# A change to a kernel

A Trainium2 kernel in raw Bass. Each change is traced through the code before it is run; then its result is given, and at the end why.

## The inputs

From the reference program:

~~~python
D_MODEL = 2048
BATCH = 1
SEQ = 256
DEPTH = 1
HEAD_DIM = 64
MIX_WIDTH = D_MODEL
SWA_WIDTH = 3 * MIX_WIDTH // 8
SWA_HEADS = SWA_WIDTH // HEAD_DIM
SWA_KV_HEADS = SWA_HEADS // 3
SWA_GROUP = SWA_HEADS // SWA_KV_HEADS
WINDOW = 128
SWA_BLOCK = 128
REL_BUCKETS = 32
REL_MAX_DIST = 128
GLA_WIDTH = 3 * MIX_WIDTH // 8
GLA_HEADS = 4
GLA_DV = GLA_WIDTH // GLA_HEADS
GLA_DK = GLA_DV // 2
GLA_LOWRANK = 16
GLA_CHUNK = 64
GATE_NORMALIZER = 16.0
GATE_LOG_MIN = -1.0
SB_WIDTH = MIX_WIDTH - SWA_WIDTH - GLA_WIDTH
SB_HEADS = SB_WIDTH // HEAD_DIM
SB_BLOCK = 128
D_FF = 4 * D_MODEL
RMS_EPS = 1e-6
NEG_INF = -1e30
PROJ_SIZES = (
    SWA_WIDTH, SWA_KV_HEADS * HEAD_DIM, SWA_KV_HEADS * HEAD_DIM,
    GLA_HEADS * GLA_DK, GLA_HEADS * GLA_DK, GLA_WIDTH, GLA_WIDTH, GLA_LOWRANK,
    SB_WIDTH, SB_WIDTH, SB_WIDTH,
)
PROJ_WIDTH = sum(PROJ_SIZES)
HEAD_DIM_2 = 128
N_Q_HEADS = 8
N_KV_HEADS = 2
GQA_GROUP = N_Q_HEADS // N_KV_HEADS
ATTN_WIDTH = N_Q_HEADS * HEAD_DIM_2
def setup_inputs(seed=0):
    out = dict(first_inputs(seed))
    for name, value in second_inputs(seed + 1).items():
        if name != "x":
            out[name + "_2"] = value
    return out
def setup_inputs(seed=0):
    import zlib
    import numpy as np
    out = dict(_drawn_inputs(seed))
    spreads = {}
    factors = {'swa_sinks': 4.109,
     'gla_gate_b': 4.218,
     'gla_norm': 3.739,
     'sb_out_norm': 2.838,
     'rel_bias_table_2': 8.0,
     'b_ada_2': 2.762,
     'pre_norm_g_2': 8.0,
     'post_norm_g_2': 8.0,
     'attn_sink_2': 8.0,
     'pool_scale_2': 8.0,
     'b_merge_2': 39.248,
     'swa_out_norm': 2.961}
    for name, (base, spread) in spreads.items():
        noise = np.random.default_rng([zlib.crc32(name.encode()), seed]).standard_normal(out[name].shape)
        drawn = base * np.exp(spread * noise) if base else spread * noise
        out[name] = __import__('jax').numpy.asarray(drawn.astype(out[name].dtype))
    for name, factor in factors.items():
        out[name] = (out[name] * factor).astype(out[name].dtype)
    return out
~~~

## The kernel

This version passes the check below. Parts that the changes do not touch are left out, as marked.

~~~python
import math
from contextlib import ExitStack
import numpy as np
import concourse.bass as bass
from concourse import mybir
from concourse.alu_op_type import AluOpType as ALU
P = 128
D_MODEL = 2048
TOK = 256
NT = TOK // P
KC = D_MODEL // P
NW = 512
D_FF = 4 * D_MODEL
EPS = 1e-6
NEG = -1e30
HD = 64
SWA_HEADS, SWA_KV, SWA_GROUP, SWA_W = 12, 4, 3, 768
GLA_HEADS, GLA_DK, GLA_DV, GLA_RANK, GLA_CHUNK = 4, 96, 192, 16, 64
SB_HEADS, SB_W = 8, 512
Q_HEADS2, KV_HEADS2, HD2 = 8, 2, 128
POOL_SIZES = (2, 4, 8, 16)
PGW = 256
PAD = max(POOL_SIZES) // 2
BUCKETS = 32
WINDOW = 128
TAB = 512
BUCKET_ROWS = BUCKETS + 1
RAW, SPLIT, AHEAD = 8, 4, 3
SUB = 2
WARM_UP = (2, 3, 4)
ADA_W = 3 * D_MODEL // 4
V_MIX, V_MLP, V_PRE, V_GAIN, V_C, V_POOL, V_FIN, V_MER, V_COLS = 0, 16, 32, 48, 64, 80, 88, 104, 136
C_ID, C_TRI, C_REV, C_SUFFIX, C_STRICT, C_NEG, C_ONES, C_CHUNK = range(8)
# ... lines 34 to 41 left out
    def buckets(n, exact, span):
        f = np.float32
        ratio = np.log(np.maximum(n, 1).astype(f) / f(exact)).astype(f) / f(math.log(WINDOW / exact))
        large = exact + (ratio * f(span - exact)).astype(np.int32)
        return np.where(n < exact, n, np.minimum(large, span - 1))
# ... lines 47 to 49 left out
    half = BUCKETS // 2
    both = np.where(-dist > 0, half, 0) + buckets(np.abs(dist), half // 2, half)
    both = np.where(np.abs(dist) <= WINDOW, both, BUCKETS)
# ... lines 53 to 61 left out
SWA_END = SWA_W + 2 * SWA_KV * HD
BLR_AT = SWA_END + 2 * GLA_HEADS * GLA_DK + 2 * GLA_HEADS * GLA_DV
SB_AT = BLR_AT + GLA_RANK
TAIL_AT = SWA_END + 4 * NW
ALL = tuple(range(KC // SUB))
IN_COLS = [(0, NW), (NW, NW), (2 * NW, SWA_END - 2 * NW),
# ... lines 68 to 72 left out
def straight_subs():
    def block(w, col, n, pairs, lhs, bank, first=True, last=True, turned=0):
        return [(w, P * SUB * p, col, n, lhs, SUB * p, bank, first and k == 0, last and k == len(pairs) - 1, turned)
                for k, p in enumerate(pairs)]
    first = []
# ... lines 78 to 93 left out
STRAIGHT = straight_subs()
QUARTERS = 4
MLP_SUBS, MERGE_SUBS = 8 * len(ALL), 3 * len(ALL)
PHASE = {}
_at = 0
for _name, _n, _turns in (("P1", len(STRAIGHT["P1"]), None), ("P2", MLP_SUBS, QUARTERS),
                          ("P3", len(STRAIGHT["P3"]), None), ("P4", MERGE_SUBS, QUARTERS),
                          ("P5", len(STRAIGHT["P5"]), None)):
    PHASE[_name] = (_at, _n, _turns)
    _at += _n * (_turns or 1)
SUBS = _at
OUT_AT = 8 * len(IN_COLS)
STAGES = []
def stage(phase, slot, name, P=0, A=0, D=0, G=0):
    STAGES.append((phase, slot, name, dict(P=P, A=A, D=D, G=G)))
stage("P1", -1, "x_T0", P=2, A=2, D=2)
for _k in range(1, 4):
    stage("P1", 2 * _k - 2, f"x_T{_k}", P=2, A=2, D=2)
stage("P1", 5, "bias_tab", P=1, A=1)
# ... lines 113 to 170 left out
for _n, _s in enumerate((100, 103, 111, 119)):
# ... lines 172 to 180 left out
for _n in range(4):
# ... lines 182 to 219 left out
stage("P3", 71, "inb8", A=1)
stage("P3", 71, "yp1", A=1, D=2)
stage("P4", 7, "gate_a", A=1)
stage("P4", 15, "gate_p", A=1)
stage("P4", 19, "br_a", D=1)
stage("P4", 23, "br_p", A=1, D=3)
for _n in range(4):
    stage("P5", 8 * _n + 7, f"o{_n}", A=2, D=1 if _n < 3 else 3)
stage("P5", 31, "fin", D=8, G=1)
def counts():
    total = dict(P=0, A=0, D=0, G=0)
    base, turn, by_slot = {}, {}, {}
    for phase, (_, _, turns) in PHASE.items():
        begin = dict(total)
        for ph, slot, name, steps in STAGES:
            if ph == phase:
                base[name] = (phase, dict(total), steps)
                by_slot.setdefault((phase, slot), []).append(name)
                for e in total:
                    total[e] += steps[e]
        turn[phase] = {e: total[e] - begin[e] if turns else 0 for e in total}
        if turns:
            for e in total:
                total[e] = begin[e] + turns * turn[phase][e]
    return base, turn, by_slot
BASE, TURN, BY_SLOT = counts()
assert [s[:2] for s in STAGES] == sorted([s[:2] for s in STAGES]), "stages in the order of their slots"
def step(e, name, k, turn=None):
    phase, before_, steps = BASE[name]
    assert 0 <= k <= steps[e], (e, name, k)
    n = before_[e] + k
    return n if turn is None else turn * TURN[phase][e] + n
def done(e, name, turn=None):
    return step(e, name, BASE[name][2][e], turn)
def program(nc, t, out):
    f32, f32r = mybir.dt.float32, mybir.dt.float32r
    ACT = mybir.ActivationFunctionType
    AX = mybir.AxisListType
    ctx = ExitStack()
    with ctx:
        def sem(name):
            return ctx.enter_context(nc.semaphore(name))
        KB = 1024
        base = (nc.sbuf_base + 31) // 32 * 32
        room = nc.sbuf_usable_end - base
        ctx.enter_context(nc.sbuf_tensor("fence", [P, room // 4 - 16], f32))
        def put(name, at, shape, dt=f32):
            size = (4 * int(np.prod(shape[1:])) + 31) // 32 * 32
            assert at + size <= room - 64, (name, at, size, room)
            return nc.alloc_sbuf_tensor_at(name, shape, dt, offset=base + at), at + size
# ... lines 270 to 273 left out
        X_AT = at
# ... lines 275 to 278 left out
        stat, at = put("stat", at, [P, 96])
        small, at = put("small", at, [P, 96])
        half, at = put("minus_half", at, [P, 8])
# ... lines 282 to 286 left out
        AR = at
        Y_AT = (room - 64 - 32 * KB) // 32 * 32
# ... lines 289 to 295 left out
        HT_AT = at
        heads_T, at = put("heads_T", HT_AT, [HD, 16, TOK])
        PR_AT = at
# ... lines 299 to 305 left out
        GW = GLA_HEADS * GLA_DK
        GV = GLA_HEADS * GLA_DV
# ... lines 308 to 327 left out
        row, at = put("gate_row", at - 4 * D_MODEL, [P, D_MODEL])
# ... lines 329 to 352 left out
        o_sb, _ = put("o_sb", AR, [P, NT, D_MODEL])
        sq, _ = put("sq", X_AT, [P, NT, NW])
        G = ctx.enter_context(nc.psum_tensor("G", [P, 2, NT, NW], f32))
        S = ctx.enter_context(nc.psum_tensor("S", [P, 4, NW], f32))
        mod_row = nc.dram_tensor("mod_scratch", (2 * D_MODEL,), f32, kind="Internal").ap()
        scratch = nc.dram_tensor("bias_scratch", (SWA_HEADS + Q_HEADS2, TAB), f32, kind="Internal").ap()
        ident = mats[:, C_ID, :]
        OPER = {"X": (x_hi, x_lo), "Y": (y_hi, y_lo), "M": (m_hi, m_lo)}
# ... lines 361 to 363 left out
        used = sem("used")
        pe_side, act_side, dve_side, pool_side = (sem(n) for n in ("pe_side", "act_side", "dve_side", "pool_side"))
        SIDE = dict(P=pe_side, A=act_side, D=dve_side, G=pool_side)
# ... lines 367 to 375 left out
        out_done = sem("out_done")
        zeros_ready = sem("zeros_ready")
        def enter(eng, name, turn=None):
            phase, before_, _ = BASE[name]
            for e in "PADG":
                if before_[e]:
                    n = before_[e]
                    eng.wait_ge(SIDE[e], n if turn is None else turn * TURN[phase][e] + n)
        def walk(eng, main, stages, ahead, first):
            for phase, (at0, n, turns) in PHASE.items():
                for name in BY_SLOT.get((phase, -1), []):
                    stages(name, None)
                if at0 == 0:
                    for s in range(first):
                        main(s, None, s)
                if turns is None:
                    for s in range(n):
                        if at0 + s + ahead < SUBS:
                            main(at0 + s + ahead, None, at0 + s + ahead)
                        for name in BY_SLOT.get((phase, s), []):
                            stages(name, None)
                else:
                    with eng.Fori(0, turns) as i:
                        for s in range(n):
                            main(at0 + s + ahead, (i, n), s + ahead, phase, i, s)
                            for name in BY_SLOT.get((phase, s), []):
                                stages(name, i)
        def count(s, loop, k=0):
            return s + k if loop is None else loop[0] * loop[1] + s + k
        def x_chunks(name):
            k = int(name[-1])
            return list(range(4 * k, 4 * k + 4))
        def mix_chunks(name):
            return {"0": [0, 1, 2, 3, 4, 5, 12, 13], "1": [14, 15], "2": list(range(6, 12))}[name[-1]]
        def last_chunks(name):
            k = int(name[-1])
            return list(range(8)) if k == 0 else [2 * k + 6, 2 * k + 7]
        def chunked(tile):
            return tile[:, :, :].rearrange("p a (c q) -> p (a c) q", q=TOK)
        block = ctx.enter_context(nc.Block())
        def width(s):
            a0, n0, _ = PHASE["P1"]
            return STRAIGHT["P1"][s][3] if s < a0 + n0 else NW
        @block.sync
        def _(sp):
            def load(s, loop, w, row0, col, n):
                if s >= RAW:
                    sp.wait_ge(lo_ready, count(s, loop, 1 - RAW))
                k = s % RAW
                sp.dma_start(raw[:, k, :, 0:n], w[row0:row0 + P * SUB, col].rearrange("(c p) n -> p c n", p=P)
                             ).then_inc(raw_in[k], 16)
            def load_dyn(s, loop, w, row0, col):
                sp.wait_ge(lo_ready, count(s, loop, 1 - RAW))
                k = s % RAW
                sp.dma_start(raw[:, k, :, :], w[row0, col].rearrange("(c p) n -> p c n", p=P)
                             ).then_inc(raw_in[k], 16)
            def load_x(k):
                sp.dma_start(x[:, :, NW * k:NW * (k + 1)], t["x"][:, NW * k:NW * (k + 1)]
                             .rearrange("(t p) n -> p t n", p=P)).then_inc(x_in[k], 16)
            def straight(phase):
                at0 = PHASE[phase][0]
                for s, (w, row0, col, n, *_r) in enumerate(STRAIGHT[phase]):
                    if phase == "P1" and s in (1, 3, 5):
                        load_x((s + 1) // 2)
                    load(at0 + s, None, t[w], row0, slice(col, col + n), n)
            sp.dma_start(mats[:, C_ID, :], t["mats"][:, C_ID, :]).then_inc(ident_in, 16)
            load_x(0)
            sp.dma_start(vecs[:, :], t["vecs"]).then_inc(vecs_in, 16)
            straight("P1")
            at0, n, turns = PHASE["P2"]
            with sp.Fori(0, turns) as i:
                for s in range(n):
                    b, p = s // 8, s % 8
                    if b < 4:
                        load_dyn(at0 + s, (i, n), t["w_mlp_in"], slice(P * SUB * p, P * SUB * (p + 1)),
                                 bass.ds(i * D_MODEL + NW * b, NW))
                    else:
                        load_dyn(at0 + s, (i, n), t["w_mlp_out"], bass.ds(i * D_MODEL + P * SUB * p, P * SUB),
                                 slice(NW * (b - 4), NW * (b - 3)))
                    if s % 4 == 3:
                        v = s // 4
                        sp.wait_ge(ada_free, i * 32 + 2 * v + 2)
                        sp.dma_start(ada_w[:, v % 2, :], t["w_ada_2"][P * v:P * (v + 1), bass.ds(i * ADA_W, ADA_W)]).then_inc(ada_in[v % 2], 16)
            straight("P3")
            at0, n, turns = PHASE["P4"]
            with sp.Fori(0, turns) as i:
                for s in range(n):
                    if s < 16:
                        w, p, extra = t["w_merge_2"], s % 8, D_MODEL * (s // 8)
                    else:
                        w, p, extra = t["w_branch_attn_2" if s < 20 else "w_branch_pool_2"], s % 4, 0
                    load_dyn(at0 + s, (i, n), w, slice(P * SUB * p, P * SUB * (p + 1)), bass.ds(i * NW + extra, NW))
            straight("P5")
            for k in range(8):
                sp.wait_ge(dve_side, step("D", "fin", k + 1))
                tt, c = k % 2, slice(NW * (k // 2), NW * (k // 2 + 1))
                sp.dma_start(out[P * tt:P * (tt + 1), c], o_sb[:, tt, c]).then_inc(out_done, 16)
            sp.wait_ge(out_done, 128)
        @block.tensor
        def _(pe):
            def swap(out_, in_):
                return nc.tensor.transpose(out_, in_, ident)
            def gemm(s, loop, slot, row_, turned=0):
                lhs, c0, bank, n, first, last = row_
                pe.wait_ge(lo_ready, count(s, loop, 1))
                hi, lo = OPER[lhs]
                if turned:
                    for c in range(SUB):
                        for j in range(turned):
                            cut = slice(P * j, P * (j + 1))
                            for k, (w, a) in enumerate(((w_hi, hi), (w_hi, lo), (w_lo, hi))):
                                ins = nc.tensor.matmul(G[:, bank, j // 2, TOK * (j % 2):TOK * (j % 2 + 1)],
                                                       w[:, s % SPLIT, c, cut], a[:, c0 + c, :],
                                                       start=first and c == 0 and k == 0 and j % 2 == 0,
                                                       stop=last and c == SUB - 1 and k == 2, skip_group_check=True)
                        for tt in range(NT if turned < NW // P else 0):
                            for k, (a, w) in enumerate(((hi, w_hi), (hi, w_lo), (lo, w_hi))):
                                ins = nc.tensor.matmul(G[:, bank, 1, TOK * tt:TOK * (tt + 1)],
                                                       a[:, c0 + c, P * tt:P * (tt + 1)],
                                                       w[:, s % SPLIT, c, P * turned:NW],
                                                       start=first and c == 0 and k == 0 and tt == 0,
                                                       stop=last and c == SUB - 1 and k == 2, skip_group_check=True)
                    ins.then_inc(used, 1)
                    return
                for c in range(SUB):
                    for tt in range(NT):
                        tok = slice(P * tt, P * (tt + 1))
                        for k, (a, w) in enumerate(((hi, w_hi), (hi, w_lo), (lo, w_hi))):
                            ins = nc.tensor.matmul(G[:, bank, tt, 0:n], a[:, c0 + c, tok], w[:, s % SPLIT, c, 0:n],
                                                   start=first and c == 0 and k == 0,
                                                   stop=last and c == SUB - 1 and k == 2)
                ins.then_inc(used, 1)
            def warm_up(n):
                for _ in range(n):
                    nc.tensor.matmul(S[:, 3, :], soft[:, 0:P], soft[:, 0:NW], start=True, stop=True)
            waits = {}
            def need(phase, s, e, value):
                waits.setdefault((phase, s), []).append((SIDE[e], value))
# ... lines 514 to 537 left out
            def loop_waits(phase, s, i):
                if phase == "P2":
                    b = s // 8
                    if s in (0, 5, 6):
                        pe.wait_ge(dve_side, i * TURN["P2"]["D"] + step("D", "up0", 0) - {0: 4, 5: 3, 6: 1}[s])
                    if s in (7, 8):
                        pe.wait_ge(dve_side, step("D", "up0", 0, i))
                    if b in (2, 3) and s % 8 == 0:
                        pe.wait_ge(act_side, done("A", f"up{b - 2}", i))
                    if b in (4, 5) and s % 8 == 0:
                        pe.wait_ge(act_side, done("A", f"up{b - 2}", i))
                    if b == 4 and s % 2 == 0:
                        pe.wait_ge(dve_side, done("D", f"hid{(s % 8) // 2}", i))
                    if b in (6, 7) and s % 8 == 0:
                        pe.wait_ge(dve_side, step("D", f"down{b - 6}", 2, i))
                else:
                    after7, after8 = (done("A", "yp1") - done("A", n) for n in ("inb7", "inb8"))
                    if s == 0:
                        pe.wait_ge(dve_side, i * TURN["P4"]["D"] + step("D", "gate_a", 0) - 3)
                        pe.wait_ge(act_side, i * TURN["P4"]["A"] + step("A", "gate_a", 0) - after7)
                    if s == 8:
                        pe.wait_ge(dve_side, i * TURN["P4"]["D"] + step("D", "gate_a", 0) - 2)
                        pe.wait_ge(act_side, i * TURN["P4"]["A"] + step("A", "gate_a", 0) - after8)
                    if s == 16:
                        pe.wait_ge(act_side, done("A", "gate_a", i))
                        pe.wait_ge(dve_side, step("D", "br_a", 0, i))
                    if s == 20:
                        pe.wait_ge(act_side, done("A", "gate_p", i))
            def main(s, loop, slot, phase=None, i=None, local=None):
                if loop is None:
                    ph = next(p for p, (a, n, tn) in PHASE.items() if tn is None and a <= s < a + n)
                    local = s - PHASE[ph][0]
                    for sm, v in waits.get((ph, local), []):
                        pe.wait_ge(sm, v)
                    w, row0, col, n, lhs, c0, bank, first, last, turned = STRAIGHT[ph][local]
                    gemm(s, None, slot, (lhs, c0, bank, n, first, last), turned)
                elif phase == "P2":
                    loop_waits(phase, local, i)
                    b, p = local // 8, local % 8
                    gemm(s, loop, slot, ("Y" if b < 4 else "X", SUB * p, (b + 1) % 2, NW, p == 0, p == 7), 4 if b < 4 else 0)
                else:
                    loop_waits(phase, local, i)
                    if local < 16:
                        b, p, last, lhs, c0 = local // 8, local % 8, 7, "Y", 0
                    else:
                        b, p, last, lhs = (local - 16) // 4, local % 4, 3, "X"
                        c0 = 8 * b
                    gemm(s, loop, slot, (lhs, c0 + SUB * p, b, NW, p == 0, p == last), 4)
# ... lines 586 to 597 left out
                        for tt in range(NT):
                            ins = swap(S[:, k % 4, TOK * c + P * tt:TOK * c + P * (tt + 1)], f(tt))
                    ins.then_inc(pe_side, 1)
            def cols(tile, at=0):
                return lambda c: (lambda tt: tile[:, tt, P * (c - at):P * (c - at + 1)])
            def stages(name, i):
                if not BASE[name][2]["P"]:
                    return
                if name.startswith("x_T"):
                    pe.wait_ge(ident_in, 16)
                    pe.wait_ge(x_in[int(name[-1])], 16)
                    turn_chunks(name, cols(x), x_chunks(name))
                    return warm_up(WARM_UP[1]) if name == "x_T0" else None
# ... lines 611 to 800 left out
        def _(act):
            def main(s, loop, slot, *_r):
                k = s % RAW
                n = width(s)
                v = 16 * (s // RAW + 1)
                act.wait_ge(raw_in[k], v if loop is None else loop[0] * (16 * loop[1] // RAW) + v)
                if s >= SPLIT:
                    act.wait_ge(used, count(s, loop, 1 - SPLIT))
                nc.scalar.activation(w_hi[:, s % SPLIT, :, 0:n], raw[:, k, :, 0:n], ACT.Copy).then_inc(hi_ready, 1)
# ... lines 810 to 826 left out
            def mean_square(name, tile, n, col):
                flat = S[:, :, :].rearrange("p a b -> p (a b)")
                for tt in range(NT):
                    if tt:
                        act.wait_ge(act_side, step("A", name, tt))
                    nc.scalar.activation(flat[:, 0:n], tile(tt), ACT.Square, scale=n ** -0.5,
                                         accum_out=stat[:, col + tt:col + tt + 1]).then_inc(act_side, 1)
            def stages(name, i):
# ... lines 835 to 975 left out
                elif name[:4] == "down":
                    n = int(name[4:])
                    for k in range(4):
# ... lines 979 to 985 left out
                        nc.scalar.activation(junk, src, ACT.Square, scale=D_MODEL ** -0.5,
                                             accum_out=stat[:, c:c + 1]).then_inc(act_side, 1)
                elif name[:5] == "win_E":
                    before_max = f"win_L{name[-1]}"
# ... lines 990 to 996 left out
                elif name[:5] == "win_S":
                    act.wait_ge(pe_side, done("P", name))
                    nc.scalar.activation(probs2_T[:, 0:2, :, :], S[:, 0, :].rearrange("p (h k q) -> p h k q", h=2, k=2),
                                         ACT.Copy).then_inc(act_side, 1)
                elif name == "pool_W":
                    act.wait_ge(pe_side, done("P", name))
                    nc.scalar.activation(yp[:, 0:4, :], S[:, 0:2, :].rearrange("p a (c q) -> p (a c) q", q=TOK),
                                         ACT.Copy).then_inc(act_side, 1)
                elif name[:2] in ("ya", "yp"):
                    n, c = int(name[-1]), 8 * (name[1] == "p")
                    act.wait_ge(dve_side, step("D", name, 1))
                    nc.scalar.activation(x_hi[:, c + 4 * n:c + 4 * n + 4, :], (yp if c else ya)[:, 4 * n:4 * n + 4, :],
                                         ACT.Copy).then_inc(act_side, 1)
                elif name in ("gate_a", "gate_p"):
                    k = 0 if name == "gate_a" else 1
                    act.wait_ge(used, count(PHASE["P4"][0], (i, MERGE_SUBS), 8 * (k + 1)))
                    for c in range(4):
                        ins = nc.scalar.activation(sig[:, k, c, :], G[:, k, c // 2, TOK * (c % 2):TOK * (c % 2 + 1)], ACT.Sigmoid,
                                                   bias=vecs[:, bass.ds(i * 4 + V_MER + KC * k + c, 1)])
                    ins.then_inc(act_side, 1)
                elif name == "br_p":
                    act.wait_ge(dve_side, step("D", name, 2, i))
                    nc.scalar.activation(m_hi[:, bass.ds(i * 4, 4), :], sig[:, 0, :, :], ACT.Copy).then_inc(act_side, 1)
                elif name[0] == "o":
                    n = int(name[1:])
                    act.wait_ge(used, PHASE["P5"][0] + 8 * (n + 1))
                    for tt in range(NT):
                        nc.scalar.activation(sq[:, tt, :], G[:, n % 2, tt, :], ACT.Square, scale=D_MODEL ** -0.5,
                                             accum_out=stat[:, 48 + 4 * tt + n:49 + 4 * tt + n]).then_inc(act_side, 1)
                else:
                    raise AssertionError(name)
            act.wait_ge(zeros_ready, 1)
            nc.scalar.activation(small[:, 95:96], soft[:, 0:1], ACT.Copy)
            walk(act, main, stages, AHEAD, AHEAD)
        @block.vector
        def _(dve):
            def main(s, loop, slot, phase=None, i=None, local=None):
                k, n = s % RAW, width(s)
                dve.wait_ge(hi_ready, count(s, loop, 1))
                nc.vector.tensor_tensor(w_lo[:, s % SPLIT, :, 0:n], raw[:, k, :, 0:n], w_hi[:, s % SPLIT, :, 0:n],
                                        ALU.subtract).then_inc(lo_ready, 1)
                if phase == "P2" and local % 2 == 0:
                    v, hf = local // 4, (local // 2) % 2
                    if local == 0:
                        dve.wait_ge(bada_in, 16)
                    if hf == 0:
                        dve.wait_ge(ada_in[v % 2], i * 128 + 16 * (v // 2 + 1))
                    dve.wait_ge(ada_free, i * 32 + 2 * v + hf + 3)
                    wide_ = ADA_W // 2
                    a = acc[:, bass.ds(i * ADA_W + wide_ * hf, wide_)]
                    nc.vector.scalar_tensor_tensor(a, ada_w[:, v % 2, wide_ * hf:wide_ * (hf + 1)], cs[:, v:v + 1], a,
                                                   ALU.mult, ALU.add).then_inc(ada_free, 1)
            def halves(name, hi, lo, chunks, i=None, gain=None):
                enter(dve, name, i)
                if name == "x_T0":
# ... lines 1052 to 1059 left out
                    else:
                        for d in range(2):
                            ins = nc.vector.scalar_tensor_tensor(
                                lo[:, c + d, :], src[:, d, :], vecs[:, gain + c + d:gain + c + d + 1],
                                hi[:, c + d, :], ALU.mult, ALU.subtract)
                        ins.then_inc(dve_side, 1)
            def rms_sum():
                nc.vector.tensor_reduce(stat[:, 56:58], stat[:, 48:56].rearrange("p (t n) -> p t n", t=2), axis=AX.X,
                                        op=ALU.add).then_inc(dve_side, 1)
                dve.wait_ge(dve_side, step("D", "o3", 1))
                nc.vector.tensor_scalar(stat[:, 58:60], stat[:, 56:58], EPS, None, ALU.add).then_inc(dve_side, 1)
            def wide(ap, n):
                return ap.unsqueeze(2).broadcast_to([ap.shape[0], ap.shape[1], n])
            def softmax_max(name, score, bias, nh, sink0, scale):
                src, dst = score
                nc.vector.scalar_tensor_tensor(dst, src, scale, bias, ALU.mult, ALU.add).then_inc(dve_side, 1)
                dve.wait_ge(dve_side, step("D", name, 1))
                nc.vector.tensor_reduce(small[:, 0:nh], dst, axis=AX.X, op=ALU.max).then_inc(dve_side, 1)
                dve.wait_ge(dve_side, step("D", name, 2))
                nc.vector.scalar_tensor_tensor(small[:, 12:12 + nh], small[:, 0:nh], -1.0, nsinks[:, sink0:sink0 + nh],
                                               ALU.mult, ALU.min).then_inc(dve_side, 1)
                dve.wait_ge(dve_side, step("D", name, 3))
                nc.vector.tensor_tensor(small[:, 24:24 + nh], sinks[:, sink0:sink0 + nh], small[:, 12:12 + nh],
                                        ALU.add).then_inc(dve_side, 1)
            def softmax_sum(name, nh):
                first_step = 1 if name[:5] == "win_M" else 2
                nc.vector.tensor_tensor(small[:, 60:60 + nh], small[:, 36:36 + nh], small[:, 48:48 + nh],
                                        ALU.add).then_inc(dve_side, 1)
                dve.wait_ge(dve_side, step("D", name, first_step))
                nc.vector.reciprocal(small[:, 72:72 + nh], small[:, 60:60 + nh]).then_inc(dve_side, 1)
            def stages(name, i):
# ... lines 1091 to 1099 left out
                if name == "mod":
                    dve.wait_ge(pe_side, done("P", name))
                    nc.vector.tensor_copy(ada_v[:, 0, :], G[:, 1, 0, 0:KC])
                    nc.vector.scalar_tensor_tensor(ada_v[:, 1, :], G[:, 1, 0, KC:2 * KC], 1.0, pre_g[:, :],
                                                   ALU.add, ALU.mult).then_inc(dve_side, 1)
                    return
                if name in ("h2_T0", "h2_scale"):
# ... lines 1107 to 1340 left out
                elif name == "br_a":
                    dve.wait_ge(used, count(PHASE["P4"][0], (i, MERGE_SUBS), 20))
                    nc.vector.tensor_tensor(sig[:, 0, :, :], G[:, 0, :, :].rearrange("p a (c q) -> p (a c) q", q=TOK),
                                            sig[:, 0, :, :], ALU.mult).then_inc(dve_side, 1)
                elif name == "br_p":
                    dve.wait_ge(used, count(PHASE["P4"][0], (i, MERGE_SUBS), 24))
                    nc.vector.tensor_tensor(sig[:, 1, :, :], G[:, 1, :, :].rearrange("p a (c q) -> p (a c) q", q=TOK),
                                            sig[:, 1, :, :], ALU.mult).then_inc(dve_side, 1)
                    dve.wait_ge(dve_side, step("D", name, 1, i))
                    nc.vector.tensor_tensor(sig[:, 0, :, :], sig[:, 0, :, :], sig[:, 1, :, :], ALU.add).then_inc(dve_side, 1)
                    dve.wait_ge(act_side, done("A", name, i))
                    nc.vector.tensor_tensor(m_lo[:, bass.ds(i * 4, 4), :], sig[:, 0, :, :], m_hi[:, bass.ds(i * 4, 4), :],
                                            ALU.subtract).then_inc(dve_side, 1)
                elif name[0] == "o":
                    n = int(name[1:])
                    dve.wait_ge(used, PHASE["P5"][0] + 8 * (n + 1))
                    c = slice(NW * n, NW * (n + 1))
                    for tt in range(NT):
                        dve.wait_ge(act_side, step("A", name, tt + 1))
                        if n == 3 and tt == 1:
                            rms_sum()
                        ins = nc.vector.tensor_tensor(o_sb[:, tt, c], G[:, n % 2, tt, :], row[:, c], ALU.mult)
                    ins.then_inc(dve_side, 1)
                elif name == "fin":
                    dve.wait_ge(pool_side, done("G", name))
                    for n in range(4):
                        c = slice(NW * n, NW * (n + 1))
                        for tt in range(NT):
                            nc.vector.scalar_tensor_tensor(o_sb[:, tt, c], o_sb[:, tt, c], stat[:, 58 + tt:59 + tt],
                                                           x[:, tt, c], ALU.mult, ALU.add).then_inc(dve_side, 1)
                else:
                    raise AssertionError(name)
            nc.vector.memset(soft[:, 0:NW], 0.0).then_inc(zeros_ready, 1)
            walk(dve, main, stages, AHEAD, AHEAD)
        @block.gpsimd
        def _(pool):
            def one_over_rms(name, src, dst, n, k0=0):
                nc.gpsimd.tensor_scalar(stat[:, dst:dst + n], stat[:, src:src + n], EPS, None, ALU.add).then_inc(pool_side, 1)
                pool.wait_ge(pool_side, step("G", name, k0 + 1))
                nc.gpsimd.tensor_tensor(stat[:, dst:dst + n], stat[:, dst:dst + n], half[:, 0:n], ALU.pow).then_inc(pool_side, 1)
            def load(dst, src, arrived):
                pool.dma_start(dst, src).then_inc(arrived, 16)
            def skewed(at_, heads):
                ap = scratch[:, :]
                return bass.AP(tensor=ap.tensor, offset=at_, ap=[[1, P], [TAB, heads], [1, TOK]])
            nc.gpsimd.memset(half[:, :], -0.5)
            nc.gpsimd.memset(rel[:, :], NEG).then_inc(setup, 1)
            pool.wait_ge(setup, 1)
            load(onehot[:, :, :], t["onehot"], table_in)
            load(rel[0:BUCKETS, 0:SWA_HEADS], t["rel_bias"], table_in)
            load(rel[0:BUCKETS, SWA_HEADS:], t["rel_bias_table_2"], table_in)
            pool.wait_ge(x_in[2], 16)
            load(mats[:, C_TRI:, :], t["mats"][:, C_TRI:, :], const_in)
            load(sinks[:, 0:SWA_HEADS], t["swa_sinks"].partition_broadcast(P), const_in)
            load(sinks[:, SWA_HEADS:], t["attn_sink_2"].partition_broadcast(P), const_in)
            pool.wait_ge(act_side, done("A", "bias_tab"))
            load(scratch[0:SWA_HEADS, :], tab[:, 0, :], tab_out)
            load(scratch[SWA_HEADS:, :], tab[0:Q_HEADS2, 1, :], tab_out)
            pool.wait_ge(tab_out, 32)
            load(bias1[:, :, :], skewed(P, SWA_HEADS), bias1_in)
            enter(pool, "x_stat")
            pool.wait_ge(act_side, done("A", "x_stat"))
            one_over_rms("x_stat", 0, 2, 2)
            enter(pool, "gla_ones")
            nc.gpsimd.memset(blr_T[:, :], 1.0).then_inc(pool_side, 1)
            load(gw[0:GLA_RANK, :], t["gla_gate_w"], gate_w_in)
            load(gw[GLA_RANK:GLA_RANK + 1, :], t["gla_gate_b"], gate_w_in)
            enter(pool, "sb_N")
            pool.wait_ge(act_side, done("A", "sb_N"))
            one_over_rms("sb_N", 8, 10, 2)
            enter(pool, "swa_N")
            pool.wait_ge(act_side, done("A", "swa_N"))
            one_over_rms("swa_N", 4, 6, 2)
            enter(pool, "gla_O")
            pool.wait_ge(act_side, done("A", "gla_O"))
            one_over_rms("gla_O", 16, 24, 8)
            enter(pool, "ada_zero")
            nc.gpsimd.memset(acc[:, 0:D_MODEL], 0.0).then_inc(ada_free, 4)
            nc.gpsimd.memset(acc[:, D_MODEL:], 0.0).then_inc(pool_side, 1)
            pool.wait_ge(pool_side, done("G", "ada_zero"))
            pool.wait_ge(ada_free, 4)
            load(acc[0:1, :], t["b_ada_2"], bada_in)
            load(norm_f[:, :], t["norm_final"].partition_broadcast(P), norm_f_in)
            pool.wait_ge(act_side, done("A", "ada_put", QUARTERS - 2))
            load(mod_row[:], acc[0:1, 0:2 * D_MODEL], mod_out)
            pool.wait_ge(mod_out, 16)
            load(mod[:, :], mod_row.rearrange("(c p) -> c p", p=P), mod_in)
            pool.wait_ge(dve_side, done("D", "fin_stat"))
            nc.gpsimd.tensor_tensor(stat[:, 84:88], stat[:, 84:88], half[:, 0:4], ALU.pow).then_inc(pool_side, 1)
            load(post[:, :], t["post_norm_g_2"].partition_broadcast(P), post_in)
            enter(pool, "inb0")
            for tt in range(NT):
                load(bias2[:, tt, :, :], skewed(SWA_HEADS * TAB + P * tt, Q_HEADS2), bias2_in)
            load(pool_edge[:, :, :, :], t["pool_m"].partition_broadcast(P), pool_in)
            enter(pool, "u_pads")
            nc.gpsimd.memset(u[:, :, 0:PAD], 0.0)
            nc.gpsimd.memset(u[:, :, PAD + TOK:], 0.0).then_inc(pool_side, 1)
            enter(pool, "pool_0")
            load(w_grp[:, :, :, :], t["w_pool_group_2"].rearrange("g (c p) n -> p g c n", p=P), grp_in)
            pool.wait_ge(dve_side, step("D", "o3", 2))
            nc.gpsimd.tensor_tensor(stat[:, 58:60], stat[:, 58:60], half[:, 0:2], ALU.pow).then_inc(pool_side, 1)
WEIGHTS = ("w_in", "w_out", "w_mlp_in", "w_mlp_out", "w_ada_2", "w_in_2", "w_merge_2", "w_branch_attn_2",
           "w_branch_pool_2", "w_out_2", "w_pool_group_2", "gla_gate_w")
def kernel(**inputs):
    import concourse.bacc as bacc
    from concourse.bass_utils import run_bass_kernel_spmd
    a = {k: np.asarray(v) for k, v in inputs.items()}
    def by_feature(v):
        return v.reshape(-1, P).T
    gains = np.concatenate([a["swa_out_norm"][0]] + [a["gla_norm"][0]] * GLA_HEADS + [a["sb_out_norm"][0]])
    mats, onehot, pool_m = constants()
    arrays = {k: a[k][0] for k in WEIGHTS}
    arrays.update(
        x=a["x"][0], mats=mats, onehot=onehot, pool_m=pool_m,
        vecs=np.concatenate([by_feature(v) for v in (a["norm_mix"], a["norm_mlp"], a["pre_norm_g_2"], gains, a["c_2"],
                                                     a["pool_scale_2"], a["norm_final"], a["b_merge_2"])], 1),
        rel_bias=a["rel_bias"], rel_bias_table_2=a["rel_bias_table_2"], swa_sinks=a["swa_sinks"][0],
        attn_sink_2=a["attn_sink_2"][0], gla_gate_b=a["gla_gate_b"], b_ada_2=a["b_ada_2"],
        norm_final=a["norm_final"], post_norm_g_2=a["post_norm_g_2"][0])
    arrays = {k: np.ascontiguousarray(v) for k, v in arrays.items()}
    nc = bacc.Bacc("TRN2", target_bir_lowering=False, num_devices=1)
    t = {k: nc.dram_tensor(f"in_{k}", v.shape, mybir.dt.from_np(v.dtype), kind="ExternalInput").ap()
         for k, v in arrays.items()}
    out = nc.dram_tensor("out", (TOK, D_MODEL), mybir.dt.float32, kind="ExternalOutput").ap()
    program(nc, t, out)
    r = run_bass_kernel_spmd(nc, [{f"in_{k}": v for k, v in arrays.items()}], core_ids=[0])
    return r.results[0]["out"].reshape(1, TOK, D_MODEL)
~~~

## The check

Each version is built for the chip and then run in the instruction-level simulator with its race detector on. The run must end, and the outputs must be finite and agree with the reference within bounds. A version can fail by a data race, a semaphore race, a deadlock, NaN or inf, wrong values, a read of memory that it has not written, or a refusal by the build. The simulator fills memory that was never written with NaN and refuses most reads of bytes that still belong to an earlier tile.

## Change 1, to the kernel above

~~~diff
--- before.py
+++ after.py
@@ -103,6 +103,7 @@
     _at += _n * (_turns or 1)
 SUBS = _at
 OUT_AT = 8 * len(IN_COLS)
+HALVED = 28
 STAGES = []
 def stage(phase, slot, name, P=0, A=0, D=0, G=0):
     STAGES.append((phase, slot, name, dict(P=P, A=A, D=D, G=G)))
@@ -223,9 +224,12 @@
 stage("P4", 15, "gate_p", A=1)
 stage("P4", 19, "br_a", D=1)
 stage("P4", 23, "br_p", A=1, D=3)
-for _n in range(4):
-    stage("P5", 8 * _n + 7, f"o{_n}", A=2, D=1 if _n < 3 else 3)
-stage("P5", 31, "fin", D=8, G=1)
+for _n in range(3):
+    stage("P5", 8 * _n + 7, f"o{_n}", A=2, D=1)
+stage("P5", HALVED, "o3_0", P=1, A=1, D=3, G=1)
+stage("P5", HALVED, "fin_0", D=4)
+stage("P5", 31, "o3_1", A=1, D=3, G=1)
+stage("P5", 31, "fin_1", A=1, D=4, G=1)
 def counts():
     total = dict(P=0, A=0, D=0, G=0)
     base, turn, by_slot = {}, {}, {}
@@ -466,16 +470,19 @@
                         w, p, extra = t["w_branch_attn_2" if s < 20 else "w_branch_pool_2"], s % 4, 0
                     load_dyn(at0 + s, (i, n), w, slice(P * SUB * p, P * SUB * (p + 1)), bass.ds(i * NW + extra, NW))
             straight("P5")
-            for k in range(8):
-                sp.wait_ge(dve_side, step("D", "fin", k + 1))
-                tt, c = k % 2, slice(NW * (k // 2), NW * (k // 2 + 1))
-                sp.dma_start(out[P * tt:P * (tt + 1), c], o_sb[:, tt, c]).then_inc(out_done, 16)
-            sp.wait_ge(out_done, 128)
+            for n in range(4):
+                sp.wait_ge(dve_side, step("D", "fin_0", n + 1))
+                c = slice(NW * n, NW * (n + 1))
+                sp.dma_start(out[0:P, c], o_sb[:, 0, c]).then_inc(out_done, 16)
+            for k, c in ((1, slice(NW, 2 * NW)), (2, slice(2 * NW, 3 * NW)), (4, slice(3 * NW + TOK, 4 * NW))):
+                sp.wait_ge(dve_side, step("D", "fin_1", k))
+                sp.dma_start(out[P:2 * P, c], o_sb[:, 1, c]).then_inc(out_done, 16)
+            sp.wait_ge(out_done, 144)
         @block.tensor
         def _(pe):
             def swap(out_, in_):
                 return nc.tensor.transpose(out_, in_, ident)
-            def gemm(s, loop, slot, row_, turned=0):
+            def gemm(s, loop, slot, row_, turned=0, tts=range(NT)):
                 lhs, c0, bank, n, first, last = row_
                 pe.wait_ge(lo_ready, count(s, loop, 1))
                 hi, lo = OPER[lhs]
@@ -498,13 +505,15 @@
                     ins.then_inc(used, 1)
                     return
                 for c in range(SUB):
-                    for tt in range(NT):
+                    for tt in tts:
                         tok = slice(P * tt, P * (tt + 1))
                         for k, (a, w) in enumerate(((hi, w_hi), (hi, w_lo), (lo, w_hi))):
                             ins = nc.tensor.matmul(G[:, bank, tt, 0:n], a[:, c0 + c, tok], w[:, s % SPLIT, c, 0:n],
                                                    start=first and c == 0 and k == 0,
                                                    stop=last and c == SUB - 1 and k == 2)
-                ins.then_inc(used, 1)
+                if NT - 1 in tts:
+                    ins.then_inc(used, 1)
+                return ins
             def warm_up(n):
                 for _ in range(n):
                     nc.tensor.matmul(S[:, 3, :], soft[:, 0:P], soft[:, 0:NW], start=True, stop=True)
@@ -570,7 +579,13 @@
                     for sm, v in waits.get((ph, local), []):
                         pe.wait_ge(sm, v)
                     w, row0, col, n, lhs, c0, bank, first, last, turned = STRAIGHT[ph][local]
-                    gemm(s, None, slot, (lhs, c0, bank, n, first, last), turned)
+                    if ph == "P5" and local == HALVED:
+                        for k in range(HALVED, len(STRAIGHT[ph])):
+                            _w, _r, _c, n_k, lhs_k, c0_k, bank_k, first_k, last_k, _t = STRAIGHT[ph][k]
+                            ins = gemm(s + k - local, None, slot + k - local, (lhs_k, c0_k, bank_k, n_k, first_k, last_k), tts=(0,))
+                        ins.then_inc(pe_side, 1)
+                    gemm(s, None, slot, (lhs, c0, bank, n, first, last), turned,
+                         (1,) if ph == "P5" and local >= HALVED else range(NT))
                 elif phase == "P2":
                     loop_waits(phase, local, i)
                     b, p = local // 8, local % 8
@@ -601,7 +616,7 @@
             def cols(tile, at=0):
                 return lambda c: (lambda tt: tile[:, tt, P * (c - at):P * (c - at + 1)])
             def stages(name, i):
-                if not BASE[name][2]["P"]:
+                if not BASE[name][2]["P"] or name == "o3_0":
                     return
                 if name.startswith("x_T"):
                     pe.wait_ge(ident_in, 16)
@@ -1017,6 +1032,17 @@
                 elif name == "br_p":
                     act.wait_ge(dve_side, step("D", name, 2, i))
                     nc.scalar.activation(m_hi[:, bass.ds(i * 4, 4), :], sig[:, 0, :, :], ACT.Copy).then_inc(act_side, 1)
+                elif name[:2] == "o3":
+                    n, tt = 3, int(name[-1])
+                    if tt == 0:
+                        act.wait_ge(pe_side, done("P", name))
+                    else:
+                        act.wait_ge(used, SUBS)
+                    nc.scalar.activation(sq[:, tt, :], G[:, n % 2, tt, :], ACT.Square, scale=D_MODEL ** -0.5,
+                                         accum_out=stat[:, 48 + 4 * tt + n:49 + 4 * tt + n]).then_inc(act_side, 1)
+                elif name == "fin_1":
+                    act.wait_ge(pool_side, done("G", "o3_1"))
+                    nc.scalar.activation(o_sb[:, 1, 0:NW], o_sb[:, 1, 0:NW], ACT.Copy, scale=stat[:, 59:60]).then_inc(act_side, 1)
                 elif name[0] == "o":
                     n = int(name[1:])
                     act.wait_ge(used, PHASE["P5"][0] + 8 * (n + 1))
@@ -1028,6 +1054,10 @@
             act.wait_ge(zeros_ready, 1)
             nc.scalar.activation(small[:, 95:96], soft[:, 0:1], ACT.Copy)
             walk(act, main, stages, AHEAD, AHEAD)
+            act.wait_ge(pool_side, done("G", "fin_1"))
+            act.dma_start(out[P:2 * P, 0:NW], o_sb[:, 1, 0:NW]).then_inc(out_done, 16)
+            act.wait_ge(dve_side, step("D", "fin_1", 3))
+            act.dma_start(out[P:2 * P, 3 * NW:3 * NW + TOK], o_sb[:, 1, 3 * NW:3 * NW + TOK]).then_inc(out_done, 16)
         @block.vector
         def _(dve):
             def main(s, loop, slot, phase=None, i=None, local=None):
@@ -1063,11 +1093,6 @@
                                 lo[:, c + d, :], src[:, d, :], vecs[:, gain + c + d:gain + c + d + 1],
                                 hi[:, c + d, :], ALU.mult, ALU.subtract)
                         ins.then_inc(dve_side, 1)
-            def rms_sum():
-                nc.vector.tensor_reduce(stat[:, 56:58], stat[:, 48:56].rearrange("p (t n) -> p t n", t=2), axis=AX.X,
-                                        op=ALU.add).then_inc(dve_side, 1)
-                dve.wait_ge(dve_side, step("D", "o3", 1))
-                nc.vector.tensor_scalar(stat[:, 58:60], stat[:, 56:58], EPS, None, ALU.add).then_inc(dve_side, 1)
             def wide(ap, n):
                 return ap.unsqueeze(2).broadcast_to([ap.shape[0], ap.shape[1], n])
             def softmax_max(name, score, bias, nh, sink0, scale):
@@ -1351,23 +1376,33 @@
                     dve.wait_ge(act_side, done("A", name, i))
                     nc.vector.tensor_tensor(m_lo[:, bass.ds(i * 4, 4), :], sig[:, 0, :, :], m_hi[:, bass.ds(i * 4, 4), :],
                                             ALU.subtract).then_inc(dve_side, 1)
+                elif name[:2] == "o3":
+                    n, tt = 3, int(name[-1])
+                    c = slice(NW * n, NW * (n + 1))
+                    dve.wait_ge(act_side, done("A", name))
+                    nc.vector.tensor_reduce(stat[:, 56 + tt:57 + tt], stat[:, 48 + 4 * tt:52 + 4 * tt], axis=AX.X,
+                                            op=ALU.add).then_inc(dve_side, 1)
+                    dve.wait_ge(dve_side, step("D", name, 1))
+                    nc.vector.tensor_scalar(stat[:, 58 + tt:59 + tt], stat[:, 56 + tt:57 + tt], EPS, None, ALU.add).then_inc(dve_side, 1)
+                    nc.vector.tensor_tensor(o_sb[:, tt, c], G[:, n % 2, tt, :], row[:, c], ALU.mult).then_inc(dve_side, 1)
                 elif name[0] == "o":
                     n = int(name[1:])
                     dve.wait_ge(used, PHASE["P5"][0] + 8 * (n + 1))
                     c = slice(NW * n, NW * (n + 1))
                     for tt in range(NT):
                         dve.wait_ge(act_side, step("A", name, tt + 1))
-                        if n == 3 and tt == 1:
-                            rms_sum()
                         ins = nc.vector.tensor_tensor(o_sb[:, tt, c], G[:, n % 2, tt, :], row[:, c], ALU.mult)
                     ins.then_inc(dve_side, 1)
-                elif name == "fin":
-                    dve.wait_ge(pool_side, done("G", name))
-                    for n in range(4):
-                        c = slice(NW * n, NW * (n + 1))
-                        for tt in range(NT):
-                            nc.vector.scalar_tensor_tensor(o_sb[:, tt, c], o_sb[:, tt, c], stat[:, 58 + tt:59 + tt],
-                                                           x[:, tt, c], ALU.mult, ALU.add).then_inc(dve_side, 1)
+                elif name[:4] == "fin_":
+                    tt = int(name[-1])
+                    dve.wait_ge(dve_side, done("D", f"o3_{tt}"))
+                    dve.wait_ge(pool_side, done("G", f"o3_{tt}"))
+                    cuts = [(NW * n, NW * (n + 1)) for n in range(4)]
+                    if tt:
+                        cuts = cuts[1:3] + [(3 * NW, 3 * NW + TOK), (3 * NW + TOK, 4 * NW)]
+                    for lo, hi in cuts:
+                        nc.vector.scalar_tensor_tensor(o_sb[:, tt, lo:hi], o_sb[:, tt, lo:hi], stat[:, 58 + tt:59 + tt],
+                                                       x[:, tt, lo:hi], ALU.mult, ALU.add).then_inc(dve_side, 1)
                 else:
                     raise AssertionError(name)
             nc.vector.memset(soft[:, 0:NW], 0.0).then_inc(zeros_ready, 1)
@@ -1437,8 +1472,11 @@
             nc.gpsimd.memset(u[:, :, PAD + TOK:], 0.0).then_inc(pool_side, 1)
             enter(pool, "pool_0")
             load(w_grp[:, :, :, :], t["w_pool_group_2"].rearrange("g (c p) n -> p g c n", p=P), grp_in)
-            pool.wait_ge(dve_side, step("D", "o3", 2))
-            nc.gpsimd.tensor_tensor(stat[:, 58:60], stat[:, 58:60], half[:, 0:2], ALU.pow).then_inc(pool_side, 1)
+            for tt in range(NT):
+                pool.wait_ge(dve_side, step("D", f"o3_{tt}", 2))
+                nc.gpsimd.tensor_tensor(stat[:, 58 + tt:59 + tt], stat[:, 58 + tt:59 + tt], half[:, 0:1], ALU.pow).then_inc(pool_side, 1)
+            pool.wait_ge(act_side, done("A", "fin_1"))
+            nc.gpsimd.tensor_tensor(o_sb[:, 1, 0:NW], o_sb[:, 1, 0:NW], x[:, 1, 0:NW], ALU.add).then_inc(pool_side, 1)
 WEIGHTS = ("w_in", "w_out", "w_mlp_in", "w_mlp_out", "w_ada_2", "w_in_2", "w_merge_2", "w_branch_attn_2",
            "w_branch_pool_2", "w_out_2", "w_pool_group_2", "gla_gate_w")
 def kernel(**inputs):
~~~

### Trace

1. Hunks in order.
   - `HALVED = 28` is added.
   - Stages `o3` and `fin` become `o3_0` (P1 A1 D3 G1), `fin_0` (D4), `o3_1` (A1 D3 G1) and `fin_1` (A1 D4 G1).
   - SP's output becomes four DMAs of token half 0 and three of half 1; the `out_done` wait goes from 128 to 144.
   - `gemm` gains `tts`; `used` rises only when half 1 is done.
   - PE `main` at slot 28 runs half 0 of four subs, increments `pe_side`, then continues with half 1.
   - PE `stages` skips `o3_0`.
   - ACT gains `o3_*`, `fin_1` and two DMAs at its end.
   - DVE loses `rms_sum` and gains `o3_*` and `fin_*`.
   - Pool gets two pow instructions and one add into `o_sb[:, 1, 0:NW]`.

2. Counter order. P5 stages in list order are o0, o1, o2, o3_0, fin_0, o3_1, fin_1 at slots 7, 15, 23, 28, 28, 31, 31, so the sorted assertion holds. With D0 the DVE total after o2, the steps are o3_0 D0+1..3, fin_0 D0+4..7, o3_1 D0+8..10, fin_1 D0+11..14. DVE's walk emits o3_0, fin_0 at slot 28 and o3_1, fin_1 at 31, the same order. With A0 the ACT total after o2: o3_0 A0+1, o3_1 A0+2, fin_1 A0+3, also in emission order. Pool's tail emits pow 0, pow 1, add, matching G0+1, G0+2, G0+3. PE's one new increment is the last P step. The counts agree.

3. Can PE at slot 28 wait for ever? Its first loop calls `gemm` for locals 28, 29, 30, 31, waiting `lo_ready` up to SUBS. DVE emits main(31) at walk slot 28 (`main(at0 + s + ahead)`, AHEAD 3) before `stages("o3_0")`; ACT does likewise. ACT's main for local 31 waits `used >= count(s, None, -3)`, which is P5 base + 28, raised by sub 27, already ahead of PE's slot 28. SP's load of local 31 needs `lo_ready` of local 23. No cycle exists. After slot 28 no main remains on ACT or DVE, so their blocking in o3_0 starves nothing.

4. Do the four weight slots survive the second pass? Locals 28..31 occupy w_hi and w_lo slots 0..3 modulo 4, each once. A later writer would be sub SUBS, which `at0 + s + ahead < SUBS` excludes. So half 1 rereads intact slots. `used` rises once per sub in the second pass, by `if NT - 1 in tts`, and ends at SUBS; in the first pass it does not rise. Slots 28..31 of the second pass pass `(1,)`. Every ordinary call keeps `range(NT)`, so its increment is unchanged.

5. Accumulation. Sub 24 carries `first`, sub 31 `last`. For half 0 the order is 24..27, then 28..31, with start only at 24; half 1 receives the same sequence later. `G[:, 1, 0, :]` and `G[:, 1, 1, :]` are 512 fp32 each, 2 KiB, a bank apiece. The Trainium skill's PSUM page says that a start clears bits only over its own bank, so splitting the order loses no partial sum.

6. Bank conflict: may ACT and DVE read half 0 while PE writes half 1? ACT waits `done("P", "o3_0")`, attached to the last half-0 matmul, and reads `G[:, 1, 0]`; PE then writes only `G[:, 1, 1]`. The same page limits collisions to one bank and quadrant. DVE reads `G[:, 1, 0]` only after `done("A", "o3_0")`. ACT's next PSUM read is `G[:, 1, 1]` after `used >= SUBS`, and DVE reads that after `done("A", "o3_1")`. No two engines meet in a bank.

7. Statistics. For tt=0 the reduction reads stat 48..51: columns 48, 49, 50 from o0..o2, 51 from o3_0. For tt=1 it reads 52..55, with 55 from o3_1. The results go to 56 and 57, and `step("D", name, 1)` orders the EPS add into 58 and 59. Pool waits step 2 and raises column 58 + tt by `half[:, 0:1]`. While Pool works on 58, DVE only computes the o_sb product and waits in fin_0 for `done("G", "o3_0")`. Column 59 is written by DVE in o3_1 before its Pool turn. The removed `rms_sum` waits have counterparts here.

8. fin_0 reads `o_sb[:, 0, :]`, whose last quarter comes from the third D step of o3_0. `dve.wait_ge(dve_side, done("D", "o3_0"))` closes that same-engine read after write, and covers o0..o2 too since that counter rises in FIFO order.

9. The first quarter of half 1, the chain over three engines. DVE wrote `o_sb[:, 1, 0:512]` in o0. ACT's `fin_1` waits `done("G", "o3_1")`, raised by Pool only after DVE step D0+9, past o0, and scales it by stat 59 in place. Pool waits `done("A", "fin_1")`, adds x, and increments. ACT waits `done("G", "fin_1")` before its DMA. DVE's own fin_1 cuts are 512:1024, 1024:1536, 1536:1792, 1792:2048, none inside 0:512. The bytes are disjoint, and the result is scale times value plus x, as in the other columns.

10. Are the operands legal? A `[P, 1]` scale on ACTIVATE is stated by the Trainium skill's ScalarE page; the bias stays default. Pool's add is SBUF only. ACT may issue a plain DMA. The 3-D slices keep partitions in dim 0. These shapes raise no question.

11. Outputs. SP sends fin_0 steps 1..4 as quarters, then fin_1 steps 1, 2, 4 as 512:1024, 1024:1536, 1792:2048. ACT sends 0:512 and, after step 3, 1536:1792. Each output byte is sent once, nine DMAs in all. 9 × 16 = 144, so the wait needs every increment, and no partial mix from the two queues can meet it.

12. Names and dispatch. `o3` and `fin` no longer exist; printed uses are all rewritten. Stage `fin_stat` also starts with `fin_`; its DVE branch is not in the printed tail, so it lies earlier in the elif chain and is taken first. Left-out PE waits (514 to 537) and earlier branches could name a removed stage or catch `fin_0`; that is not decidable here. PE's walk arguments are also left out, but `main` derives `local` from s, so the halving follows s whatever they are.

13. Weighing: no fault is found. The riskiest new access is ACT's in-place scaling of `o_sb[:, 1, 0:NW]`, ordered by `act.wait_ge(pool_side, done("G", "o3_1"))` before and by Pool's wait on `done("A", "fin_1")` after. The remaining doubt sits in unprinted name dispatch. The forecast is a pass.

Verdict before the run: it passes the check (chance of passing: 88 in 100).

### Result

The version passed the check. It also gave the right result on a Trainium2 chip.

## Why change 1 passed

A near version failed with a data race:

~~~text
PsumBankConflict: PSUM bank conflict (core 0): Activation READ(G) and the earlier DVE READ(G) both use PSUM bank 2, partitions 0-31, and nothing orders them: the earlier instruction is DVE instruction #1085 and engine Activation is only synchronized with DVE instructions through #1084.
Prior Instruction I-12189 : DVE TensorTensor wait:S[pe_side]>=80 out=[dt.float32@o_sb_118_set+1536:[[4096, 128], [1, 512]]] in=[dt.float32@G_set+1024:[[2048, 128], [1, 512]], dt.float32@gate_row_96_set+1536:[[2048, 128], [1, 512]]] op=AluOpType.mult  update:S[dve_side]++1
[cut]
~~~

From that version to this one:

~~~diff
--- before.py
+++ after.py
@@ -1380,14 +1380,10 @@
                     n, tt = 3, int(name[-1])
                     c = slice(NW * n, NW * (n + 1))
-                    if tt == 0:
-                        dve.wait_ge(pe_side, done("P", name))
-                    else:
-                        dve.wait_ge(used, SUBS)
-                    nc.vector.tensor_tensor(o_sb[:, tt, c], G[:, n % 2, tt, :], row[:, c], ALU.mult).then_inc(dve_side, 1)
                     dve.wait_ge(act_side, done("A", name))
                     nc.vector.tensor_reduce(stat[:, 56 + tt:57 + tt], stat[:, 48 + 4 * tt:52 + 4 * tt], axis=AX.X,
                                             op=ALU.add).then_inc(dve_side, 1)
-                    dve.wait_ge(dve_side, step("D", name, 2))
+                    dve.wait_ge(dve_side, step("D", name, 1))
                     nc.vector.tensor_scalar(stat[:, 58 + tt:59 + tt], stat[:, 56 + tt:57 + tt], EPS, None, ALU.add).then_inc(dve_side, 1)
+                    nc.vector.tensor_tensor(o_sb[:, tt, c], G[:, n % 2, tt, :], row[:, c], ALU.mult).then_inc(dve_side, 1)
                 elif name[0] == "o":
                     n = int(name[1:])
@@ -1400,4 +1396,5 @@
                 elif name[:4] == "fin_":
                     tt = int(name[-1])
+                    dve.wait_ge(dve_side, done("D", f"o3_{tt}"))
                     dve.wait_ge(pool_side, done("G", f"o3_{tt}"))
                     cuts = [(NW * n, NW * (n + 1)) for n in range(4)]
@@ -1477,5 +1474,5 @@
             load(w_grp[:, :, :, :], t["w_pool_group_2"].rearrange("g (c p) n -> p g c n", p=P), grp_in)
             for tt in range(NT):
-                pool.wait_ge(dve_side, done("D", f"o3_{tt}"))
+                pool.wait_ge(dve_side, step("D", f"o3_{tt}", 2))
                 nc.gpsimd.tensor_tensor(stat[:, 58 + tt:59 + tt], stat[:, 58 + tt:59 + tt], half[:, 0:1], ALU.pow).then_inc(pool_side, 1)
             pool.wait_ge(act_side, done("A", "fin_1"))
~~~

The easiest place to break is `G[:, 1, 0, :]`, where ACT's Square and DVE's multiply both read one half of the last output block. In this version DVE first executes `dve.wait_ge(act_side, done("A", name))` and multiplies by `row[:, c]` last, so its PSUM read starts only after ACT's has completed.

The near version multiplied first, after `dve.wait_ge(pe_side, done("P", name))`, the same event that releases ACT. Its message names that pair: a DVE TensorTensor waiting `pe_side>=80`, reading `G_set+1024`, against an Activation read of bank 2. Offset 1024 over 512 fp32 per bank is bank 2, which is `G[:, 1, 0, :]`. The deciding rule is in the message and in the Trainium skill's PSUM page, which agree: two engines reading one bank and quadrant unordered is a conflict.

Other waits change with the multiply. The EPS result is now the second D step, so Pool can wait `step("D", f"o3_{tt}", 2)`. The product is now the third, which Pool's wait no longer covers, so `fin_` waits `done("D", f"o3_{tt}")` before it reads `o_sb`.

PE filling half 1 meanwhile uses a different bank, `G[:, 1, 1, :]`.

The trace in hindsight. The forecast was right. Step 6 decided it: it found that DVE reads `G[:, 1, 0]` only after `done("A", "o3_0")`, the order whose absence produced the near version's message. Steps 7 and 8 closed the two follow-on orders, Pool's step 2 and the `o_sb` product. Recounted, nine DMAs give 144, and the D steps D0+1 to D0+14 agree.



Step 5's "Sub 24 carries `first`, sub 31 `last`" rests on the left-out part of `straight_subs`. Step 12's placing of the `fin_stat` branch is sound: the kernel before the change passed, no branch of its printed DVE tail takes that name, and the final `else` raises. The pass settles that no left-out wait names a removed stage and that no left-out branch wrongly takes a new one.

To carry over. When a reordering lets two engines start on one bank and quadrant of a matmul result from the same PE event, check that one engine's PSUM read waits for the other's completion, and that each later wait names the step which now produces the value it needs.
